# Windowed attention, gated linear attention and squared-ReLU feed-forward over prompt and sample

A Trainium2 kernel in Tile, and a series of changes to it. Each change is traced through the code, then its result is given.

The kernel runs an attention phase, a gated linear attention phase and a feed-forward phase; large products split each operand into a high and a low `F32R` part and issue three matmuls. Generators such as `decay` and `gla_tile` are tasks: `tick` resumes those whose due time has passed on `self.clock`, which `mm` and `tr` advance by estimated TensorE time, and `_resume` reads the clock before it runs a segment. `_pe` chains every TensorE instruction in the order of emission, while work on other engines may be reordered around waits. In `gla_phase`, `project` handles two prompt tiles at a time, with the 32-row sample tile added to half 0, and spawns one `gla_tile` per tile. Tiles alternate between the two `Qb` buffers by `cnt[0] % 2`, and the other working tiles take slots from small pools.

## The inputs

The reference program's inputs, by name, type and shape:

~~~text
x_prompt: float32 [1, 2048, 1024]
x_sample: float32 [1, 32, 1024]
cache_k: float32 [1, 1, 128, 2, 64]
cache_v: float32 [1, 1, 128, 2, 64]
state_gla: float32 [1, 1, 4, 64, 128]
g_mix: float32 [1, 1024]
w_in: float32 [1, 1024, 2320]
w_alpha: float32 [1, 16, 256]
b_alpha: float32 [1, 256]
g_q: float32 [1, 64]
g_k: float32 [1, 64]
sinks: float32 [1, 8]
g_gla_out: float32 [1, 128]
w_out: float32 [1, 1024, 1024]
g_ffn: float32 [1, 1024]
w_up: float32 [1, 1024, 4096]
w_down: float32 [1, 4096, 1024]
~~~

## The kernel

This version passes the check below. Parts that the changes do not touch are left out, as marked.

~~~python
from contextlib import ExitStack
import numpy as np
import concourse.bass as bass
import concourse.tile as tile
from concourse import mybir
from concourse._compat import with_exitstack
F32 = mybir.dt.float32
F32R = mybir.dt.float32r
I32 = mybir.dt.int32
AF = mybir.ActivationFunctionType
ALU = mybir.AluOpType
AX = mybir.AxisListType
PSUM = bass.MemoryType.PSUM
DRAM = bass.MemoryType.DRAM
NOSYNC = mybir.DependencyInfo(mybir.DependencyClass.NoSync, mybir.DependencyReason.DATA)
P = 128
D = 1024
KB = D // P
NT = 16
NS = 32
EPS = 1e-6
LEVELS = (64, 32, 16, 8, 4, 2, 1)
class Builder:
    def __init__(self, ctx, tc, a, o, nt=NT, ffn=True):
# ... lines 25 to 28 left out
        pool = lambda name, bufs, **kw: ctx.enter_context(tc.tile_pool(name=name, bufs=bufs, **kw))
# ... lines 30 to 38 left out
        dt = lambda shape, name: self.dram.tile(shape, F32, tag=name, name=name)
# ... lines 40 to 46 left out
    def rows(self, t):
        return NS if t == self.nt else P
    def x_src(self, t):
        return self.a["x_sample"] if t == self.nt else self.a["x_prompt"][t * P : (t + 1) * P, :]
    def y_dst(self, t):
        return self.o["y_sample"] if t == self.nt else self.o["y_prompt"][t * P : (t + 1) * P, :]
    def io_tile(self, name):
        return self.io.tile([P, D], F32, tag="io", name=name)
    def w_tile(self, name):
        return self.w.tile([P, 2048], F32R, tag="w", name=name)
    def tok_pair(self, name, n):
        return tuple(
            self.tok.tile([P, KB * 384], F32R, tag="tok", name=f"{name}{x}")[:, : KB * n].rearrange("p (k t) -> p k t", k=KB)
            for x in "hl"
        )
    def ps_m(self, name):
        return self.psm.tile([P, 512], F32, tag="mm", name=name)
    def ps_s(self, name):
        return self.pss.tile([P, 512], F32, tag="s2", name=name)
    def _pe(self, ins, ns):
        if self.last_pe is not None:
            self.tc.add_manual_dep(ins.ins, self.last_pe.ins.name, NOSYNC, reason="program order")
        self.last_pe = ins
        self.clock += ns
    def mm(self, out, lhsT, rhs, start, stop):
        n = 1
        for d in rhs.shape[1:]:
            n *= d
        m = 1
        for d in lhsT.shape[1:]:
            m *= d
        if rhs.dtype == F32R:
            ns = max(n / 2.4 + 2.5, 0.835 * m)
        else:
            ns = max(4 * n / 2.4 + 5, 2 * 0.835 * m)
        self._pe(self.T.matmul(out, lhsT, rhs, start=start, stop=stop), ns)
    def tr(self, out, in_):
        r = in_.shape[0]
        self._pe(self.T.transpose(out=out, in_=in_, identity=self.ident[:r, :r]), 109)
    def spawn(self, gen, delay=0):
        task = [self.clock + delay, self.seq, gen]
        self.seq += 1
        self.tasks.append(task)
        return task
    def _resume(self, task):
        try:
            task[0] = self.clock + next(task[2])
        except StopIteration:
            task[2] = None
            self.tasks.remove(task)
    def tick(self):
        while True:
            due = [t for t in self.tasks if t[0] <= self.clock]
            if not due:
                return
            self._resume(min(due, key=lambda t: (t[0], t[1])))
    def finish(self, *tasks):
        tasks = tasks or list(self.tasks)
        while any(t[2] is not None for t in tasks):
            t = min((t for t in self.tasks if any(t is x for x in tasks)), key=lambda t: (t[0], t[1]))
            self.clock = max(self.clock, t[0])
            self._resume(t)
    def mm3(self, ps, lh, ll, rh, rl, first, last):
        self.mm(ps, lh, rh, first, False)
        self.mm(ps, lh, rl, False, False)
        self.mm(ps, ll, rh, False, last)
    def gemm(self, ps, lh, ll, rh, rl):
        for kb in range(KB):
            self.mm3(ps, lh(kb), ll(kb), rh(kb), rl(kb), kb == 0, kb == KB - 1)
            if kb % 2:
                self.tick()
    def bcast_load(self, pool, src, n, name, tag=None):
        t = pool.tile([P, n], F32, tag=tag or name, name=name)
        self.Q.dma_start(t, src.broadcast_to([P, n]))
        return t
    def rsqrt(self, ms, r, n, name):
        V = self.V
        y = self.small.tile([P, 16], F32, tag="rsq_y", name=f"rsq_y_{name}")[:r, :n]
        q = self.small.tile([P, 16], F32, tag="rsq_q", name=f"rsq_q_{name}")[:r, :n]
        yi = y.bitcast(I32)
        V.tensor_scalar(out=yi, in0=ms.bitcast(I32), scalar1=1, scalar2=None, op0=ALU.logical_shift_right)
        V.tensor_scalar(out=yi, in0=yi, scalar1=-1, scalar2=0x5F3759DF, op0=ALU.mult, op1=ALU.add)
        for _ in range(3):
            V.tensor_tensor(out=q, in0=y, in1=y, op=ALU.mult)
            V.scalar_tensor_tensor(out=q, in0=q, scalar=-0.5, in1=ms, op0=ALU.mult, op1=ALU.mult)
            V.scalar_tensor_tensor(out=y, in0=q, scalar=1.5, in1=y, op0=ALU.add, op1=ALU.mult)
        return y
    def rms_rows(self, xt, xn, r, g, name):
        ss = self.small.tile([P, 1], F32, tag="ss", name=f"ss_{name}")[:r]
        self.S.activation(xn[:r], xt[:r], AF.Square, accum_out=ss)
        self.V.tensor_scalar(out=ss, in0=ss, scalar1=1.0 / D, scalar2=EPS, op0=ALU.mult, op1=ALU.add)
        rstd = self.rsqrt(ss, r, 1, name)
        self.V.scalar_tensor_tensor(out=xn[:r], in0=xt[:r], scalar=rstd, in1=g[:r], op0=ALU.mult, op1=ALU.mult)
    def transpose_split(self, xn, r, hi, lo, off, name):
        for half in range(2):
            pt = self.ps_s(f"pt_{name}_{half}").rearrange("p (k t) -> p k t", k=4)[:, :, :r]
            for k in range(4):
                kb = half * 4 + k
                self.tr(pt[:, k, :], xn[:r, kb * P : (kb + 1) * P])
            h = hi[:, half * 4 : half * 4 + 4, off : off + r]
            self.S.activation(h, pt, AF.Copy)
            self.V.tensor_tensor(
                out=lo[:, half * 4 : half * 4 + 4, off : off + r], in0=pt, in1=h.bitcast(F32), op=ALU.subtract
            )
    def split_weight(self, src, hi, lo, name, hi_eng="act", lo_eng="pool"):
        k, c = src.shape[1], src.shape[2]
        sv = self.io_tile(f"st_{name}")[:, : k * c].rearrange("p (k c) -> p k c", k=k)
        self.Q.dma_start(sv, src)
        if hi_eng == "act":
            self.S.activation(hi, sv, AF.Copy)
        else:
            self.V.tensor_copy(hi, sv)
        eng = self.G if lo_eng == "pool" else self.V
        eng.tensor_tensor(out=lo, in0=sv, in1=hi.bitcast(F32), op=ALU.subtract)
    def cols_pair(self, w, c0, name, engs=(("act", "pool"), ("act", "pool")), n=256, tiles=None):
        h, l = tiles or (self.w_tile(f"{name}h"), self.w_tile(f"{name}l"))
        h, l = (x[:, : KB * n].rearrange("p (k c) -> p k c", k=KB) for x in (h, l))
        for i, k in enumerate((0, 4)):
            ks = slice(k, k + 4)
            self.split_weight(w[:, ks, c0 : c0 + n], h[:, ks, :], l[:, ks, :], f"{name}{i}", *engs[i])
        return h, l
    def rows_pair(self, w, k0, name):
        h, l = self.w_tile(f"{name}h"), self.w_tile(f"{name}l")
        h, l = (x.rearrange("p (k c) -> p k c", k=2) for x in (h, l))
        for i in range(2):
            self.split_weight(w[:, k0 + i : k0 + i + 1, :], h[:, i : i + 1], l[:, i : i + 1], f"{name}{i}")
        return h, l
    def attention_phase(self):
# ... lines 175 to 177 left out
        with ExitStack() as ctx:
            wx = ctx.enter_context(tc.tile_pool(name="wx1a", bufs=1))
            wk = ctx.enter_context(tc.tile_pool(name="wk1a", bufs=2))
            c = ctx.enter_context(tc.tile_pool(name="c1a", bufs=1))
            fronts, nT, st = {}, {}, {}
            def load_x(t):
                xt = self.io_tile(f"x1a_{t}")
                Q.dma_start(xt[: self.rows(t)], self.x_src(t))
                return xt
# ... lines 187 to 211 left out
            wr = [
                self.cols_pair(w_in, 1792, "wr0", eng),
                self.cols_pair(
                    w_in, 2048, "wr1", eng, tiles=[wx.tile([P, 2048], F32R, tag=f"wr1{x}", name=f"wr1{x}") for x in "hl"]
                ),
            ]
            gq = c.tile([P, 1], F32, tag="gq", name="gq")
            gk = c.tile([P, 2, 64], F32, tag="gk", name="gk")
            snk = c.tile([P, 4], F32, tag="snk", name="snk")
            snks = c.tile([P, 2], F32, tag="snks", name="snks")
# ... lines 222 to 233 left out
            nsnk = c.tile([P, 4], F32, tag="nsnk", name="nsnk")
            nsnks = c.tile([P, 2], F32, tag="nsnks", name="nsnks")
            V.tensor_scalar(out=nsnk, in0=snk, scalar1=-1.0, scalar2=None, op0=ALU.mult)
            V.tensor_scalar(out=nsnks, in0=snks, scalar1=-1.0, scalar2=None, op0=ALU.mult)
            def token_gemm(ps, t, w):
                h, l, off = nT[t]
                ts = slice(off, off + self.rows(t))
                self.gemm(ps, lambda kb: h[:, kb, ts], lambda kb: l[:, kb, ts], lambda kb: w[0][:, kb, :], lambda kb: w[1][:, kb, :])
            def project_qkv(t):
                r = self.rows(t)
                qk = wk.tile([P, 5, 2, 64], F32, tag="qk", name=f"qk_{t}", bufs=3)
                sq = wk.tile([P, 5, 2, 64], F32, tag="sq", name=f"sq_{t}", bufs=1)
                v = wk.tile([P, P], F32, tag="v", name=f"v_{t}", bufs=4)
# ... lines 247 to 258 left out
                ss = self.small.tile([P, 10], F32, tag="ssqk", name=f"ssqk_{t}")[:r]
# ... lines 260 to 264 left out
                kn = wk.tile([P, P], F32, tag="kn", name=f"kn_{t}")
# ... lines 266 to 275 left out
            def project_gate(t):
                r = self.rows(t)
                rg = self.io_tile(f"rg_{t}")
                for b in range(2):
                    ps = self.ps_m(f"zr_{t}_{b}")[:r, :256]
                    token_gemm(ps, t, wr[b])
                    V.tensor_copy(rg[:r, b * 256 : (b + 1) * 256], ps)
                Q.dma_start(self.rgd[t], rg[:r, :512])
            def softmax_tail(rsum, negm, snk_b, n, name):
                es = self.small.tile([P, 8], F32, tag="es", name=f"es_{name}")[:, :n]
                V.tensor_tensor(out=es, in0=negm, in1=snk_b, op=ALU.add)
                S.activation(es, es, AF.Exp)
                V.tensor_tensor(out=es, in0=es, in1=rsum, op=ALU.add)
                V.reciprocal(es, es)
                return es
            def transposed_qk(t, qk, kn):
                r = self.rows(t)
                pt = self.ps_s(f"qTp_{t}").rearrange("p (j t) -> p j t", j=4)[:, :, :r]
                for j in range(4):
                    self.tr(pt[:, j], qk[:r, j].rearrange("p v d -> p (v d)"))
                pk = self.ps_s(f"kTp_{t}")[:, :r]
                self.tr(pk, kn[:r])
                return pt, pk
            def attend_sample(qk, kn, v):
                ck = wk.tile([P, P], F32, tag="ck", name="ck", bufs=1)
                cv = wk.tile([P, P], F32, tag="cv", name="cv", bufs=1)
# ... lines 302 to 305 left out
                qT = wk.tile([P, 4, NS], F32, tag="qTs", name="qTs", bufs=1)
                V.tensor_scalar(out=qT, in0=pt, scalar1=gq, scalar2=None, op0=ALU.mult)
                W = P + NS
                kS = wk.tile([P, W], F32, tag="kS", name="kS", bufs=1)
# ... lines 310 to 314 left out
                Pt = wk.tile([P, 2, W], F32, tag="Ps", name="P_s", bufs=1)
                negm = self.small.tile([P, 2], F32, tag="negm_s", name="negm_s", bufs=1)
                rsum = self.small.tile([P, 2], F32, tag="rsum_s", name="rsum_s", bufs=1)
                mx = self.small.tile([P, 2], F32, tag="mx_s", name="mx_s", bufs=1)
# ... lines 319 to 336 left out
                pB = wk.tile([P, 512], F32, tag="pB", name="pB_s")
                pA = wk.tile([P, 512], F32, tag="pA", name="pA_s")
# ... lines 339 to 350 left out
                aT = wk.tile([P, 4, P], F32, tag="aT", name="aT_s")
                S.activation(aT[:, :, :NS], o[:, :, :NS], AF.Copy)
                Q.dma_start(self.mixT[nt][:, 0:4, :], aT[:, :, :NS])
            def attend(t, qk, kn, v):
                yield 5500
                pt, pk = transposed_qk(t, qk, kn)
                qT = wk.tile([P, 2, 4, 64], F32, tag="qT", name=f"qT_{t}")
# ... lines 358 to 361 left out
                kW = wk.tile([P, 2 * P], F32, tag="kW", name=f"kW_{t}", bufs=3)
# ... lines 363 to 365 left out
                v2 = wk.tile([64, P], F32, tag="v2", name=f"v2_{t}", bufs=3)
                G.tensor_copy(v2, v[64:P, :])
                st[t] = (kW, v, v2)
                yield 1500
                negm = self.small.tile([P, 2, 4], F32, tag="negm", name=f"negm_{t}")
                rsum = self.small.tile([P, 2, 4], F32, tag="rsum", name=f"rsum_{t}")
                mx = self.small.tile([P, 2, 4], F32, tag="mx", name=f"mx_{t}")
                rds, Pc, parts = [], [], []
                for ch in range(2):
                    if t == 0:
                        parts.append([(v, 0, 64)] if ch == 0 else [(v, 0, P)])
                        k0 = P
                    elif ch == 0:
                        parts.append([(st[t - 1][1], 0, P), (v, P, 64)])
                        k0 = 0
                    else:
                        parts.append([(v, 64, P), (st[t - 1][2], 0, 64)])
                        k0 = 64
                    n = sum(p[2] for p in parts[ch])
                    Pt = wk.tile([P, 4, 192], F32, tag="P", name=f"P_{t}_{ch}", bufs=4)
                    Pc.append(Pt)
                    for kvh in range(2):
                        hp = slice(kvh * 64, kvh * 64 + 64)
# ... lines 389 to 396 left out
                        V.scalar_tensor_tensor(
                            out=negm[:, ch, us], in0=mx[:, ch, us], scalar=-0.125, in1=nsnk[:, us], op0=ALU.mult, op1=ALU.min
                        )
                        for jp in range(2):
# ... lines 401 to 405 left out
                    rd = softmax_tail(rsum[:, ch], negm[:, ch], snk, 4, f"{t}_{ch}")
                    (G if ch == 0 else V).tensor_tensor(
                        out=Pt[:, :, :n], in0=Pt[:, :, :n], in1=rd.unsqueeze(2).broadcast_to([P, 4, n]), op=ALU.mult
                    )
                    yield 2500
                yield 3500
                o = self.ps_s(f"O_{t}").rearrange("p (f t) -> p f t", f=4)
                for ch in range(2):
                    ops = []
                    for vt, a0, m in parts[ch]:
# ... lines 416 to 418 left out
                        pT = wk.tile([P, 512], F32, tag="pA" if m == P else "pB", name=f"pS_{t}_{ch}_{m}")
                        S.activation(pT[:m], pp[:m], AF.Copy)
                        ops.append((vt, m, pT[:m].rearrange("p (v jp jj t) -> p v jp jj t", v=2, jp=2, jj=2)))
                    yield 1500
                    for kvh in range(2):
                        cs = slice(kvh * 64, kvh * 64 + 64)
                        for jj in range(2):
                            out = o[jj * 64 : jj * 64 + 64, 2 * kvh : 2 * kvh + 2, ch * 64 : ch * 64 + 64]
                            for i, (vt, m, pv) in enumerate(ops):
                                self.mm(out, vt[:m, cs], pv[:, kvh, :, jj, :], i == 0, i == len(ops) - 1)
                aT = wk.tile([P, 4, P], F32, tag="aT", name=f"aT_{t}")
                S.activation(aT, o, AF.Copy)
                Q.dma_start(self.mixT[t][:, 0:4, :], aT)
            for g in [[nt]] + [[t, t + 1] for t in range(0, nt, 2)]:
                for t in g:
                    self.finish(fronts[t])
                    i = order.index(t)
                    if i + 1 < len(order) and order[i + 1] not in fronts:
                        fronts[order[i + 1]] = self.spawn(front(order[i + 1]))
                    z = project_qkv(t)
                    self.spawn(attend_sample(*z) if t == nt else attend(t, *z))
                    if t != nt - 2:
                        project_gate(t)
                    if t == nt - 1:
                        project_gate(t - 1)
            self.prepare_gla()
            self.finish()
    def prepare_gla(self):
        w_in = self.a["w_in"].rearrange("(k p) n -> p k n", p=P)
        eng = (("act", "pool"), ("dve", "dve"))
        tiles = [self.const.tile([P, KB * 16], F32R, tag=f"wca{x}", name=f"wca{x}") for x in "hl"]
        self.wca = self.cols_pair(w_in, 2304, "wca", eng, n=16, tiles=tiles)
        self.wqg = self.cols_pair(w_in, 768, "wqg", eng)
        self.wkg = self.cols_pair(w_in, 1024, "wkg", eng)
        self.wvg = [self.cols_pair(w_in, 1280 + 256 * b, f"wvg{b}", eng) for b in range(2)]
    def gla_phase(self):
        tc, a, V, S, G, Q = self.tc, self.a, self.V, self.S, self.G, self.Q
        nt = self.nt
        with ExitStack() as ctx:
            wk = ctx.enter_context(tc.tile_pool(name="wk1b", bufs=2))
            c = ctx.enter_context(tc.tile_pool(name="c1b", bufs=1))
            masks = c.tile([P, 7, 64], I32, tag="masks", name="masks")
            d0 = c.tile([P, 288], F32, tag="d0", name="d0")
            wal = c.tile([16, 256], F32, tag="wal", name="wal")
            bal = c.tile([P, 2], F32, tag="bal", name="bal")
            one = c.tile([P, 1], F32, tag="one", name="one")
            ones = c.tile([P, 2], F32, tag="ones", name="ones")
            Q.dma_start(wal, a["w_alpha"])
            Q.dma_start(bal, a["b_alpha"])
            Q.dma_start(d0, a["resets"])
            Q.dma_start(masks, a["masks"])
            ggla = self.bcast_load(c, a["g_gla_out"], P, "ggla")
            V.memset(one, 1.0)
            V.memset(ones, 0.0)
            V.memset(ones[:64, 0:1], 1.0)
            V.memset(ones[64:, 1:2], 1.0)
            St = {}
            for key in ("p", "s"):
                St[key] = c.tile([P, 2, 2, P], F32, tag=f"S{key}", name=f"S{key}")
                G.memset(St[key], 0.0)
            Qb = [c.tile([P, 7, 2, 2, 64], F32, tag=f"Qb{i}", name=f"Qb{i}") for i in range(2)]
            for x in Qb:
                G.memset(x, 0.0)
            for p in range(2):
                for hh in range(2):
                    Q.dma_start(St["s"][hh * 64 : hh * 64 + 64, p, hh, :], a["state_gla"][2 * p + hh])
            halves = [[2 * i, 2 * i + 1] for i in range(nt // 2)]
            halves[0] = halves[0] + [nt]
            nT, vg, vready, cnt = {}, {}, set(), [0]
            def load_tokens(h):
                nT[h] = self.tok_pair(f"nTb_{h}", 288)
                off = 0
                for t in halves[h]:
                    r = self.rows(t)
                    for x, src in zip(nT[h], self.nTd[t]):
                        Q.dma_start(x[:, :, off : off + r].bitcast(F32), src)
                    off += r
            def load_gate(t):
                r = self.rows(t)
                vg[t] = self.io_tile(f"vg_{t}")
                g = vg[t][:r, 512:]
                Q.dma_start(g, self.rgd[t])
                S.activation(g, g, AF.Silu)
                gv = g.rearrange("p (h v) -> p h v", h=4)
                G.tensor_tensor(out=gv, in0=gv, in1=ggla[:r].unsqueeze(1).broadcast_to([r, 4, P]), op=ALU.mult)
            def project(h):
                tiles = halves[h]
                N = sum(self.rows(t) for t in tiles)
                nh, nl = nT[h]
                rh, rl = (lambda kb: nh[:, kb, :N]), (lambda kb: nl[:, kb, :N])
                wca, wqg, wkg, wvg = self.wca, self.wqg, self.wkg, self.wvg
                ps = self.ps_m(f"zca_{h}")[:16, :N]
                self.gemm(ps, lambda kb: wca[0][:, kb, :], lambda kb: wca[1][:, kb, :], rh, rl)
                ca = wk.tile([16, 288], F32, tag="ca", name=f"ca_{h}", bufs=1)
                V.tensor_copy(ca[:, :N], ps)
                qg = wk.tile([P, 2, 288], F32, tag="qg", name=f"qg_{h}")
                kg = wk.tile([P, 2, 288], F32, tag="kg", name=f"kg_{h}")
                cc = wk.tile([P, 2, 288], F32, tag="cc", name=f"cc_{h}")
                la = wk.tile([P, 2, 288], F32, tag="la", name=f"la_{h}", bufs=1)
                def decay():
                    yield 1200
                    for p in range(2):
                        ps = self.ps_s(f"la_{h}_{p}")[:, :N]
                        self.mm(ps, wal[:, p * P : (p + 1) * P], ca[:, :N], True, True)
                        S.activation(la[:, p, :N], ps, AF.Abs, bias=bal[:, p : p + 1])
                        V.tensor_scalar(
                            out=cc[:, p, :N], in0=ps, scalar1=bal[:, p : p + 1], scalar2=0.0, op0=ALU.add, op1=ALU.min
                        )
                    S.activation(la[:, :, :N], la[:, :, :N], AF.Exp, scale=-1.0)
                    S.activation(la[:, :, :N], la[:, :, :N], AF.Ln, bias=one)
                    V.tensor_tensor(out=la[:, :, :N], in0=cc[:, :, :N], in1=la[:, :, :N], op=ALU.subtract)
                    for p in range(2):
                        V.tensor_tensor_scan(
                            out=cc[:, p, :N], data0=d0[:, :N], data1=la[:, p, :N], initial=0.0, op0=ALU.mult, op1=ALU.add
                        )
                dec = self.spawn(decay())
                for wt, dst, sc in ((wqg, qg, 0.125), (wkg, kg, 1.0)):
                    for p in range(2):
                        ps = self.ps_m(f"zqk_{h}_{p}_{sc}")[:, :N]
                        cols = slice(p * P, (p + 1) * P)
                        self.gemm(ps, lambda kb: wt[0][:, kb, cols], lambda kb: wt[1][:, kb, cols], rh, rl)
                        S.activation(dst[:, p, :N], ps, AF.Copy, scale=sc)
                self.finish(dec)
                off = 0
                for i, t in enumerate(tiles):
                    r = self.rows(t)
                    load_gate(t)
                    task = self.spawn(gla_tile(t, off, qg, kg, cc))
                    self.tick()
                    ts = slice(off, off + r)
                    for b in range(2):
                        ps = self.ps_m(f"zv_{t}_{b}")[:r, :256]
                        self.gemm(
                            ps, lambda kb: nh[:, kb, ts], lambda kb: nl[:, kb, ts], lambda kb: wvg[b][0][:, kb, :],
                            lambda kb: wvg[b][1][:, kb, :],
                        )
                        S.activation(vg[t][:r, b * 256 : (b + 1) * 256], ps, AF.Copy)
                    vready.add(t)
                    off += r
            def gla_tile(t, off, qg, kg, cc):
                L = self.rows(t)
                key = "s" if t == nt else "p"
                St_ = St[key]
                tk = slice(off, off + L)
                q, k, cv = qg[:, :, tk], kg[:, :, tk], cc[:, :, tk]
                lv = [m for m in LEVELS if m < L]
                NL = len(lv)
                first = key == "p" and t == 0
                Qt = Qb[cnt[0] % 2]
                cnt[0] += 1
                ec = wk.tile([P, 2, P], F32, tag="ec", name=f"ec_{t}")
                S.activation(ec[:, :, :L], cv, AF.Exp, scale=1.0 / 16)
                qk = wk.tile([P, 2, P], F32, tag="qkp", name=f"qkp_{t}", bufs=1)
                V.tensor_tensor(out=qk[:, :, :L], in0=q, in1=k, op=ALU.mult)
                if not first:
                    Qc = wk.tile([P, 2, P], F32, tag="Qc", name=f"Qc_{t}")
                    V.tensor_tensor(out=Qc[:, :, :L], in0=q, in1=ec[:, :, :L], op=ALU.mult)
                Es = []
                for gi, g_ in enumerate([list(range(0, 4)), list(range(4, NL + 1))]):
                    E = wk.tile([P, 4, 2, P], F32, tag="E", name=f"E_{t}_{gi}", bufs=3)
                    for s_, li in enumerate(g_):
                        ev = E[:, s_, :, :L]
                        if li == NL:
                            G.tensor_tensor(
                                out=ev, in0=cv[:, :, L - 1 : L].broadcast_to([P, 2, L]), in1=cv, op=ALU.subtract
                            )
                            continue
                        m = lv[li]
                        nb = L // (2 * m)
                        c5 = cv.rearrange("q p (n h m) -> q p n h m", h=2, m=m)
# ... lines 589 to 591 left out
                        G.tensor_tensor(out=e5[:, :, :, 1, :], in0=c5[:, :, :, 1, :], in1=ref, op=ALU.subtract)
                    n = len(g_)
                    S.activation(E[:, :n, :, :L], E[:, :n, :, :L], AF.Exp, scale=1.0 / 16)
                    for s_, li in enumerate(g_):
                        if li == NL:
                            continue
                        m = lv[li]
                        for hh in range(2):
                            hp = slice(hh * 64, hh * 64 + 64)
                            V.tensor_tensor(
                                out=Qt[hp, li, :, hh, : L // 2].rearrange("q p (n m) -> q p n m", m=m),
                                in0=q[hp].rearrange("q p (n h m) -> q p n h m", h=2, m=m)[:, :, :, 1, :],
                                in1=E[hp, s_, :, :L].rearrange("q p (n h m) -> q p n h m", h=2, m=m)[:, :, :, 1, :],
                                op=ALU.mult,
                            )
                    V.tensor_tensor(
                        out=E[:, :n, :, :L], in0=E[:, :n, :, :L], in1=k.unsqueeze(1).broadcast_to([P, n, 2, L]), op=ALU.mult
                    )
                    Es.append(E)
                yield 9000
                def K(li):
                    return Es[0][:, li] if li < 4 else Es[1][:, li - 4]
                AT = wk.tile([P, 4, P], F32, tag="AT", name=f"AT_{t}")
                ps = self.ps_s(f"dg_{t}")
                for p in range(2):
                    self.mm(ps[:L, 2 * p : 2 * p + 2], qk[:, p, :L], ones, True, True)
                dg = self.small.tile([P, 4], F32, tag="dg", name=f"dg_{t}")
                V.tensor_copy(dg[:L], ps[:L, :4])
                for hd in range(4):
                    S.activation(AT[:L, hd, :L], self.ident[:L, :L], AF.Copy, scale=dg[:L, hd : hd + 1])
                pk = self.ps_s(f"kdp_{t}")
                kd = K(NL)
                for p in range(2):
                    self.tr(pk[:L, p * P : (p + 1) * P], kd[:, p, :L])
                kdT = wk.tile([P, 256], F32, tag="kdT", name=f"kdT_{t}")
                S.activation(kdT[:L], pk[:L, :256], AF.Copy)
                for l0 in range(0, NL, 2):
                    ps = self.ps_s(f"A{l0}_{t}")
                    for li in range(l0, min(l0 + 2, NL)):
                        m = lv[li]
                        nb = L // (2 * m)
                        c0 = (li - l0) * 256
                        for p in range(2):
                            out = ps[:L, c0 + p * 128 : c0 + p * 128 + 128].rearrange("s (h x) -> s h x", h=2)
                            self.mm(out[:, :, : L // 2], K(li)[:, p, :L], Qt[:, li, p, :, : L // 2], True, True)
                        V.copy_predicated(
                            AT[:L, :, :L].rearrange("s a (n h m) -> s a n h m", h=2, m=m)[:, :, :, 1, :],
# ... lines 639 to 645 left out
                        )
                    yield 800
                while t not in vready:
                    yield 500
                v, g = vg[t][:, :512], vg[t][:, 512:]
                o = self.ps_s(f"go_{t}")
                for p in range(2):
                    if not first:
                        self.mm(
                            o[:L, p * 256 : p * 256 + 256], Qc[:, p, :L], St_[:, p].rearrange("k h v -> k (h v)"), True, False
                        )
                    for hh in range(2):
# ... lines 658 to 666 left out
                for p in range(2):
                    for hh in range(2):
                        hp = slice(hh * 64, hh * 64 + 64)
                        V.scalar_tensor_tensor(
                            out=St_[hp, p, hh, :], in0=St_[hp, p, hh, :], scalar=ec[hp, p, L - 1 : L], in1=ds[hp, p, hh, :],
                            op0=ALU.mult, op1=ALU.add,
                        )
                og = wk.tile([P, 512], F32, tag="og", name=f"og_{t}", bufs=1)
                S.activation(og[:L], o[:L], AF.Square)
                ss = self.small.tile([P, 4], F32, tag="ssg", name=f"ssg_{t}")[:L]
                V.reduce_sum(ss, og[:L].rearrange("p (h v) -> p h v", h=4), axis=AX.X)
                V.tensor_scalar(out=ss, in0=ss, scalar1=1.0 / P, scalar2=EPS, op0=ALU.mult, op1=ALU.add)
                rs = self.rsqrt(ss, L, 4, f"g{t}")
                for hd in range(4):
                    cs = slice(hd * P, (hd + 1) * P)
                    V.scalar_tensor_tensor(
                        out=og[:L, cs], in0=o[:L, cs], scalar=rs[:, hd : hd + 1], in1=g[:L, cs], op0=ALU.mult, op1=ALU.mult
                    )
                yield 7000
                pg = self.ps_s(f"gTp_{t}").rearrange("p (h t) -> p h t", h=4)[:, :, :L]
                for hd in range(4):
                    self.tr(pg[:, hd], og[:L, hd * P : (hd + 1) * P])
                gT = wk.tile([P, 4, P], F32, tag="gT", name=f"gT_{t}")
                S.activation(gT[:, :, :L], pg, AF.Copy)
                Q.dma_start(self.mixT[t][:, 4:8, :], gT[:, :, :L])
            load_tokens(0)
            for h in range(len(halves)):
                if h + 1 < len(halves):
                    load_tokens(h + 1)
                project(h)
            self.prepare_ffn()
            self.finish()
            for key, name in (("p", "s_prompt"), ("s", "s_sample")):
                for p in range(2):
                    for hh in range(2):
                        Q.dma_start(self.o[name][2 * p + hh], St[key][hh * 64 : hh * 64 + 64, p, hh, :])
    def load_wout(self, pi):
        w_out = self.a["w_out"].rearrange("(k p) n -> p k n", p=P)
        return [self.cols_pair(w_out, 256 * b, f"wo{pi}_{b}") for b in range(4)]
    def prepare_ffn(self):
        if not self.with_ffn:
            return
        self.gffn = self.bcast_load(self.const, self.a["g_ffn"], D, "gffn", tag="gvec")
        self.wo = self.load_wout(0)
    def ffn_phase(self, pieces):
        tc, a, V, S, G, Q = self.tc, self.a, self.V, self.S, self.G, self.Q
        with ExitStack() as ctx:
            wk = ctx.enter_context(tc.tile_pool(name="wk2", bufs=2))
            w_up = a["w_up"].rearrange("(k p) n -> p k n", p=P)
            w_dn = a["w_down"].rearrange("(k p) n -> p k n", p=P)
            NF = a["w_up"].shape[1] // 256
            wo = self.wo
            def load_mix(t):
                r = self.rows(t)
                m = self.io_tile(f"m_{t}")[:, : KB * r].rearrange("p (k t) -> p k t", k=KB)
                Q.dma_start(m, self.mixT[t])
                mh, ml = (
                    wk.tile([P, 1536], F32R, tag=f"u{x}", name=f"m{x}_{t}")[:, : KB * r].rearrange("p (k t) -> p k t", k=KB)
# ... lines 725 to 731 left out
            def hidden(t, y, hn, pair, off):
                r = self.rows(t)
                self.rms_rows(y, hn, r, self.gffn, f"h{t}")
                yield 5500
                self.transpose_split(hn, r, *pair, off, f"h{t}")
            for pi, groups in enumerate(pieces):
# ... lines 738 to 746 left out
                for i, t in enumerate(tiles):
# ... lines 748 to 751 left out
                    y = ys[t] = wk.tile([P, D], F32, tag="y", name=f"y_{t}", bufs=7)
# ... lines 753 to 759 left out
                def weights(b):
                    return self.cols_pair(w_up, 256 * b, f"wu{pi}_{b}"), self.rows_pair(w_dn, 2 * b, f"wd{pi}_{b}")
                yT = None
                nw = weights(0)
                for b in range(NF):
                    (uph, upl), (dnh, dnl) = nw
                    us = []
                    for gi, (g, fm) in enumerate(groups):
# ... lines 768 to 770 left out
                        uh, ul = (
                            wk.tile([P, 1536], F32R, tag=f"u{x}", name=f"u{x}_{pi}_{b}_{gi}", bufs=None)[:, : 2 * N].rearrange(
# ... lines 773 to 777 left out
                        for mi in range(2):
# ... lines 779 to 783 left out
                            rr = wk.tile([P, 384], F32, tag="rr", name=f"rr_{pi}_{b}_{gi}_{mi}")[:, :N]
                            S.activation(rr, ps, AF.Relu)
                            uhs = uh[:, mi, :]
                            S.activation(uhs, rr, AF.Square)
                            V.tensor_tensor(out=rr, in0=rr, in1=rr, op=ALU.mult)
                            V.tensor_tensor(out=ul[:, mi, :], in0=rr, in1=uhs.bitcast(F32), op=ALU.subtract)
                    if b + 1 < NF:
                        nw = weights(b + 1)
                    elif pi + 1 < len(pieces):
                        wo = self.load_wout(pi + 1)
                    for (uh, ul), (g, fm) in zip(us, groups):
                        N = sum(self.rows(t) for t in g)
                        if fm:
                            if b == 0:
                                yT = wk.tile([P, KB, N], F32, tag="yT", name=f"yT_{pi}", bufs=1)
                            for f in range(KB):
# ... lines 800 to 803 left out
                                if b == 0:
                                    S.activation(yT[:, f, :], ps, AF.Copy)
                                else:
                                    V.tensor_tensor(out=yT[:, f, :], in0=yT[:, f, :], in1=ps, op=ALU.add)
                            if b == NF - 1:
                                off = 0
                                for t in g:
                                    r = self.rows(t)
                                    for fh in range(2):
# ... lines 813 to 815 left out
                                        fs = slice(fh * 512, (fh + 1) * 512)
                                        V.tensor_tensor(out=ys[t][:r, fs], in0=ys[t][:r, fs], in1=ps, op=ALU.add)
                                    Q.dma_start(self.y_dst(t), ys[t][:r])
                                    off += r
                            continue
                        off = 0
                        for t in g:
                            r = self.rows(t)
                            for fh in range(2):
                                fs = slice(fh * 512, (fh + 1) * 512)
                                ps = self.ps_s(f"dn_{t}_{b}_{fh}")[:r]
                                for mi in range(2):
                                    self.mm3(
                                        ps, uh[:, mi, off : off + r], ul[:, mi, off : off + r], dnh[:, mi, fs], dnl[:, mi, fs], mi == 0, mi == 1
                                    )
                                V.tensor_tensor(out=ys[t][:r, fs], in0=ys[t][:r, fs], in1=ps, op=ALU.add)
                            if b == NF - 1:
                                Q.dma_start(self.y_dst(t), ys[t][:r])
                            off += r
    def build(self):
        a, nt = self.a, self.nt
        self.ident = self.const.tile([P, P], F32, tag="ident", name="ident")
        self.gmix = self.bcast_load(self.const, a["g_mix"], D, "gmix", tag="gvec")
# ... lines 839 to 841 left out
        if self.with_ffn:
            if nt == 16:
                pieces = [
                    [([0, 1, 2], False), ([3, 4, nt], True)],
                    [([5, 6, 7], False), ([8, 9], False)],
                    [([10, 11, 12], False), ([13, 14, 15], False)],
                ]
            else:
                pieces = [[([0, 1], False), (list(range(2, nt)) + [nt], True)]]
            self.ffn_phase(pieces)
@with_exitstack
def hybrid_kernel(ctx: ExitStack, tc: tile.TileContext, a, o, nt=NT, ffn=True):
    Builder(ctx, tc, a, o, nt, ffn).build()
def _arrays(inputs):
    A = {k: np.asarray(v) for k, v in inputs.items()}
    T = A["x_prompt"].shape[1]
    out = {
        "x_prompt": A["x_prompt"].reshape(T, D),
        "x_sample": A["x_sample"].reshape(NS, D),
        "cache_k": A["cache_k"].reshape(P, P),
        "cache_v": A["cache_v"].reshape(P, P),
# ... lines 863 to 875 left out
    }
    out["ident"] = np.eye(P, dtype=np.float32)
    s = np.arange(P)
    masks = np.zeros((P, 7, 64), np.int32)
    for i, m in enumerate(LEVELS):
        blk = np.arange(64) // m
        masks[:, i, :] = (s[:, None] // (2 * m) == blk[None, :]) & (s[:, None] % (2 * m) < m)
    out["masks"] = masks
    resets = np.ones((P, 288), np.float32)
    resets[:, ::P] = 0.0
    out["resets"] = resets
    return {k: np.ascontiguousarray(v) for k, v in out.items()}
_OUTS = {
    "y_prompt": (2048, D),
    "y_sample": (NS, D),
    "k_prompt": (P, P),
    "v_prompt": (P, P),
    "s_prompt": (4, 64, P),
    "k_sample": (NS, P),
    "v_sample": (NS, P),
    "s_sample": (4, 64, P),
}
_SHAPES = {
    "y_prompt": (1, 2048, D),
    "y_sample": (1, NS, D),
    "k_prompt": (1, 1, P, 2, 64),
    "v_prompt": (1, 1, P, 2, 64),
    "s_prompt": (1, 1, 4, 64, P),
    "k_sample": (1, 1, NS, 2, 64),
    "v_sample": (1, 1, NS, 2, 64),
    "s_sample": (1, 1, 4, 64, P),
}
def kernel(**inputs):
# ... lines 909 to 912 left out
    for name, arr in _arrays(inputs).items():
        arrays[f"in_{name}"] = arr
        a[name] = nc.dram_tensor(f"in_{name}", arr.shape, mybir.dt.from_np(arr.dtype), kind="ExternalInput").ap()
    for name, shape in _OUTS.items():
        o[name] = nc.dram_tensor(f"out_{name}", shape, F32, kind="ExternalOutput").ap()
    with tile.TileContext(nc) as tc:
        hybrid_kernel(tc, a, o)
    r = _run(nc, [arrays], core_ids=[0])
    return tuple(r.results[0][f"out_{name}"].reshape(_SHAPES[name]) for name in _OUTS)
~~~

## The check

Each version is built for the chip and then run in the instruction-level simulator with its race detector on. The run must end, and the outputs must be finite and agree with the reference within bounds. A version can fail by a data race (a PSUM bank conflict among them), a semaphore race, a deadlock, NaN or inf, wrong values, a read of memory that it has not written, or a refusal by the build. The simulator fills memory that was never written with NaN and refuses most reads of bytes that still belong to an earlier tile. Tile gives a tile its slot at its first write; tiles of one tag take their slots in the order in which the code first writes them, while other ready work may be reordered; a deadlock over slots is found when the kernel is built.

## Change 1, to the kernel above

~~~diff
--- before.py
+++ after.py
@@ -509,12 +509,12 @@
                 wca, wqg, wkg, wvg = self.wca, self.wqg, self.wkg, self.wvg
                 ps = self.ps_m(f"zca_{h}")[:16, :N]
                 self.gemm(ps, lambda kb: wca[0][:, kb, :], lambda kb: wca[1][:, kb, :], rh, rl)
-                ca = wk.tile([16, 288], F32, tag="ca", name=f"ca_{h}", bufs=1)
+                tmp = self.io_tile(f"la_{h}")
+                la, ca = tmp[:, :576].rearrange("p (q t) -> p q t", q=2), tmp[:16, 576:864]
                 V.tensor_copy(ca[:, :N], ps)
                 qg = wk.tile([P, 2, 288], F32, tag="qg", name=f"qg_{h}")
                 kg = wk.tile([P, 2, 288], F32, tag="kg", name=f"kg_{h}")
                 cc = wk.tile([P, 2, 288], F32, tag="cc", name=f"cc_{h}")
-                la = wk.tile([P, 2, 288], F32, tag="la", name=f"la_{h}", bufs=1)
                 def decay():
                     yield 1200
                     for p in range(2):
@@ -566,16 +566,16 @@
                 first = key == "p" and t == 0
                 Qt = Qb[cnt[0] % 2]
                 cnt[0] += 1
+                qk = wk.tile([P, 2, P], F32, tag="qkp", name=f"qkp_{t}", bufs=1)
+                V.tensor_tensor(out=qk[:, :, :L], in0=q, in1=k, op=ALU.mult)
                 ec = wk.tile([P, 2, P], F32, tag="ec", name=f"ec_{t}")
                 S.activation(ec[:, :, :L], cv, AF.Exp, scale=1.0 / 16)
-                qk = wk.tile([P, 2, P], F32, tag="qkp", name=f"qkp_{t}", bufs=1)
-                V.tensor_tensor(out=qk[:, :, :L], in0=q, in1=k, op=ALU.mult)
                 if not first:
                     Qc = wk.tile([P, 2, P], F32, tag="Qc", name=f"Qc_{t}")
                     V.tensor_tensor(out=Qc[:, :, :L], in0=q, in1=ec[:, :, :L], op=ALU.mult)
                 Es = []
                 for gi, g_ in enumerate([list(range(0, 4)), list(range(4, NL + 1))]):
-                    E = wk.tile([P, 4, 2, P], F32, tag="E", name=f"E_{t}_{gi}", bufs=3)
+                    E = wk.tile([P, 4, 2, P], F32, tag="E", name=f"E_{t}_{gi}", bufs=4)
                     for s_, li in enumerate(g_):
                         ev = E[:, s_, :, :L]
                         if li == NL:
~~~

The change moves `la` and `ca` from `wk` tiles into one `io` tile, computes `qk` before `ec` in `gla_tile`, and gives tag `E` four slots. Two things are to be checked: whether the `io` slot behind `tmp` can be obtained and released without a circular wait against the `vg` tiles, and whether each `qk` write can get the single `qkp` slot from the previous tile.

`V.tensor_copy(ca[:, :N], ps)` is the first write of `tmp`, and the scan in `decay` ends its use. `self.finish(dec)` emits that scan before the half's first `load_gate`, so releasing `tmp` needs no `vg` of its own half. When half 1 writes `tmp`, only the sample's `vg` may still have accesses to emit: tile 1's last reads are emitted during the sample's `zv` matmuls, and in later halves the second tile's during the `zca` matmuls. That makes two open `io` tiles, the same number as the two `vg` tiles open at a second `load_gate`. No wait points at work behind `tmp`.

The two `dg` matmuls read `qk`. Tile 1 starts 48 `zv` matmuls of 109.2 ns, 5240 ns, after tile 0, whose `dg` matmuls are due at 9000. Tile 1's `qk` write therefore waits for them. They need only tile 0's data, and `_pe` places them before tile 1's `dg`, due at 14240. Other VectorE work passes the waiting write, so the slot is handed on.

Verdict: it passes the check.

Result: the version passed the check.

## Change 2, to the kernel above

~~~diff
--- before.py
+++ after.py
@@ -619,6 +619,9 @@
                 V.tensor_copy(dg[:L], ps[:L, :4])
                 for hd in range(4):
                     S.activation(AT[:L, hd, :L], self.ident[:L, :L], AF.Copy, scale=dg[:L, hd : hd + 1])
+                yield 9000
+                def K(li):
+                    return Es[0][:, li] if li < 4 else Es[1][:, li - 4]
                 pk = self.ps_s(f"kdp_{t}")
                 kd = K(NL)
                 for p in range(2):
~~~

The change inserts a second `yield 9000` and a second definition of `K` in `gla_tile`, between the `AT` writes and the `kd` transposes. Two things are to be checked: whether each tile's matmuls read its `Qb` buffer before the tile two later writes it, and whether the three `E` slots can be released in time for the tiles in flight.

Tile 0 and the sample both get `Qb[0]`, since `halves[0]` is 0, 1, sample. Tile 0 resumes at the tick of 9170 ns, emits 428 ns of `dg` matmuls, and its `K` segment is now due at 18170. Tile 1's `zv` ends at 2 × 5240 + 428 = 10908, where the sample starts and emits its products into `Qt`. Tile 0's `K(li)` matmuls come after those writes and must wait for them, and would read the sample's queries.

The three `E` slots go to tile 0's two tiles and tile 1's first. Tile 1's second `E` is next in the tag, and the sample's first stands behind it. Tile 0's first is freed by its levels 0 to 3, its second by later levels, and tile 1's first by matmuls due after 23240. So tile 0's level-0 matmul waits for a sample product, the product for the sample's `E`, that for tile 1's second `E`, and that for the slot which this matmul must free. The deadlock is found at build, before the wrong queries could be read. The repeated `K` is identical and harmless.

Verdict: it deadlocks.

Result: the version deadlocked.

~~~text
DeadlockException: Deadlock detected!
Tile ec_16_5751 (needed by I-5752, InstActivation from kernel.py::570) is waiting for a slot of tag 'ec' of pool 'wk1b' (bufs=2); all of that tag's slots are held by ec_0_5549, ec_1_5644.
Tile E_1_1_5669 (needed by I-5670, InstTensorTensor from kernel.py::591) is waiting for a slot of tag 'E' of pool 'wk1b' (bufs=3); all of that tag's slots are held by E_0_0_5553, E_0_1_5572, E_1_0_5650.
Tile vg_4_6739 (needed by I-6740, InstDMACopy from kernel.py::500) is waiting for a slot of tag 'io' of pool 'io' (bufs=5); all of that tag's slots are held by vg_0_5545, vg_16_5747, vg_1_5640, vg_2_6223, vg_3_6320.
[cut]
~~~

## Change 3, on top of change 1

~~~diff
--- before.py
+++ after.py
@@ -458,7 +458,7 @@
             wk = ctx.enter_context(tc.tile_pool(name="wk1b", bufs=2))
             c = ctx.enter_context(tc.tile_pool(name="c1b", bufs=1))
             masks = c.tile([P, 7, 64], I32, tag="masks", name="masks")
-            d0 = c.tile([P, 288], F32, tag="d0", name="d0")
+            d0 = c.tile([P, 544], F32, tag="d0", name="d0")
             wal = c.tile([16, 256], F32, tag="wal", name="wal")
             bal = c.tile([P, 2], F32, tag="bal", name="bal")
             one = c.tile([P, 1], F32, tag="one", name="one")
@@ -483,8 +483,9 @@
                 for hh in range(2):
                     Q.dma_start(St["s"][hh * 64 : hh * 64 + 64, p, hh, :], a["state_gla"][2 * p + hh])
             halves = [[2 * i, 2 * i + 1] for i in range(nt // 2)]
-            halves[0] = halves[0] + [nt]
+            halves[0] = [nt] + halves[0]
             nT, vg, vready, cnt = {}, {}, set(), [0]
+            glas = []
             def load_tokens(h):
                 nT[h] = self.tok_pair(f"nTb_{h}", 288)
                 off = 0
@@ -506,6 +507,7 @@
                 N = sum(self.rows(t) for t in tiles)
                 nh, nl = nT[h]
                 rh, rl = (lambda kb: nh[:, kb, :N]), (lambda kb: nl[:, kb, :N])
+                resets = d0[:, :288] if h == 0 else d0[:, 288:]
                 wca, wqg, wkg, wvg = self.wca, self.wqg, self.wkg, self.wvg
                 ps = self.ps_m(f"zca_{h}")[:16, :N]
                 self.gemm(ps, lambda kb: wca[0][:, kb, :], lambda kb: wca[1][:, kb, :], rh, rl)
@@ -529,7 +531,7 @@
                     V.tensor_tensor(out=la[:, :, :N], in0=cc[:, :, :N], in1=la[:, :, :N], op=ALU.subtract)
                     for p in range(2):
                         V.tensor_tensor_scan(
-                            out=cc[:, p, :N], data0=d0[:, :N], data1=la[:, p, :N], initial=0.0, op0=ALU.mult, op1=ALU.add
+                            out=cc[:, p, :N], data0=resets, data1=la[:, p, :N], initial=0.0, op0=ALU.mult, op1=ALU.add
                         )
                 dec = self.spawn(decay())
                 for wt, dst, sc in ((wqg, qg, 0.125), (wkg, kg, 1.0)):
@@ -542,8 +544,10 @@
                 off = 0
                 for i, t in enumerate(tiles):
                     r = self.rows(t)
+                    if len(glas) > 1:
+                        self.finish(glas[-2])
                     load_gate(t)
-                    task = self.spawn(gla_tile(t, off, qg, kg, cc))
+                    glas.append(self.spawn(gla_tile(t, off, qg, kg, cc)))
                     self.tick()
                     ts = slice(off, off + r)
                     for b in range(2):
@@ -571,7 +575,7 @@
                 ec = wk.tile([P, 2, P], F32, tag="ec", name=f"ec_{t}")
                 S.activation(ec[:, :, :L], cv, AF.Exp, scale=1.0 / 16)
                 if not first:
-                    Qc = wk.tile([P, 2, P], F32, tag="Qc", name=f"Qc_{t}")
+                    Qc = wk.tile([P, 2, P], F32, tag="Qc", name=f"Qc_{t}", bufs=1)
                     V.tensor_tensor(out=Qc[:, :, :L], in0=q, in1=ec[:, :, :L], op=ALU.mult)
                 Es = []
                 for gi, g_ in enumerate([list(range(0, 4)), list(range(4, NL + 1))]):
@@ -619,6 +623,9 @@
                 V.tensor_copy(dg[:L], ps[:L, :4])
                 for hd in range(4):
                     S.activation(AT[:L, hd, :L], self.ident[:L, :L], AF.Copy, scale=dg[:L, hd : hd + 1])
+                yield 9000
+                def K(li):
+                    return Es[0][:, li] if li < 4 else Es[1][:, li - 4]
                 pk = self.ps_s(f"kdp_{t}")
                 kd = K(NL)
                 for p in range(2):
@@ -881,8 +888,8 @@
         blk = np.arange(64) // m
         masks[:, i, :] = (s[:, None] // (2 * m) == blk[None, :]) & (s[:, None] % (2 * m) < m)
     out["masks"] = masks
-    resets = np.ones((P, 288), np.float32)
-    resets[:, ::P] = 0.0
+    resets = np.ones((P, 544), np.float32)
+    resets[:, [0, NS, NS + P, 288, 288 + P]] = 0.0
     out["resets"] = resets
     return {k: np.ascontiguousarray(v) for k, v in out.items()}
 _OUTS = {
~~~

The change puts the sample tile first, widens `d0` for two reset patterns, finishes `glas[-2]` before each new tile, gives `Qc` one slot and adds a second yield. Two things are to be checked: whether a tile's `Qc` write can wait for the previous tile's reads without a deadlock, and whether the zeros and widths of `resets` match the tiles of every half.

Before a new tile starts, `self.finish(glas[-2])` runs the tile two back to its end; its `zv` matmuls are already emitted, so its `vready` loop ends. Only the previous tile can still hold `Qc`. The new `Qc` is written by VectorE and read by its own tile's `o` matmuls. The previous prompt tile started at least 5240 ns earlier, has the same yields, and `tick` takes the smallest due time, so its `o` matmuls stand first in the `_pe` chain. New-tile matmuls that may precede them read tokens, weights, `qk`, `E` and `Qt`, never `Qc`. Tile 0 has no `Qc`, and the sample is finished before tile 1 starts. No circle forms, and the same `finish` orders each `Qb` reuse.

Half 0 holds 32 + 128 + 128 = 288 columns, with tiles at 0, 32 and 160; the zeros `0, NS, NS + P` are those columns. Later halves use `d0[:, 288:]`, 256 columns of 544, where zeros 288 and 416 fall at 0 and 128. Both widths equal `N`, and `load_tokens` walks the same `halves[h]`.

Verdict: it passes the check.

Result: the version passed the check.

## Change 4, on top of change 3

~~~diff
--- before.py
+++ after.py
@@ -612,9 +612,7 @@
                         out=E[:, :n, :, :L], in0=E[:, :n, :, :L], in1=k.unsqueeze(1).broadcast_to([P, n, 2, L]), op=ALU.mult
                     )
                     Es.append(E)
-                yield 9000
-                def K(li):
-                    return Es[0][:, li] if li < 4 else Es[1][:, li - 4]
+                yield 3000
                 AT = wk.tile([P, 4, P], F32, tag="AT", name=f"AT_{t}")
                 ps = self.ps_s(f"dg_{t}")
                 for p in range(2):
~~~

The change replaces the first `yield 9000` and its copy of `K` in `gla_tile` with `yield 3000`, leaving the later yield and `K` in place. Two things are to be checked: whether the one `Qc` slot can pass between consecutive tiles without a circular wait, and whether the `AT` slots are free when the `dg` block is emitted earlier.

A new prompt tile's `Qc` write may wait for the previous tile's `o` matmuls. The previous tile was spawned at least 5240 ns earlier with the same yields, 3000, 9000 and the 800s, and both `tick` and `finish` pick the earliest due task of those they run, so its `o` matmuls are emitted first and `_pe` keeps that order. What the new tile may place before them is its `zv`, `dg`, `kd` and level matmuls, and none of these reads `Qc`. The write waits on VectorE while other VectorE work goes past it, so the slot passes without a circle.

`AT` has two slots. `self.finish(glas[-2])` stands before `load_gate(t)` and emits every access of the `AT` two tiles back before the new tile is spawned. The `dg` block, now 3000 after the start instead of 9000, still follows that call, so at most the previous and the new `AT` are open. The previous `dg` matmuls are emitted no later than the fifth tick of their own tile's `zv`, after 3275 of its 5240 ns, so the single `qkp` slot waits only on earlier work.

Verdict: it passes the check.

Result: the version passed the check.

## Change 5, on top of change 3

~~~diff
--- before.py
+++ after.py
@@ -575,11 +575,11 @@
                 ec = wk.tile([P, 2, P], F32, tag="ec", name=f"ec_{t}")
                 S.activation(ec[:, :, :L], cv, AF.Exp, scale=1.0 / 16)
                 if not first:
-                    Qc = wk.tile([P, 2, P], F32, tag="Qc", name=f"Qc_{t}", bufs=1)
+                    Qc = wk.tile([P, 2, P], F32, tag="Qc", name=f"Qc_{t}")
                     V.tensor_tensor(out=Qc[:, :, :L], in0=q, in1=ec[:, :, :L], op=ALU.mult)
                 Es = []
                 for gi, g_ in enumerate([list(range(0, 4)), list(range(4, NL + 1))]):
-                    E = wk.tile([P, 4, 2, P], F32, tag="E", name=f"E_{t}_{gi}", bufs=4)
+                    E = wk.tile([P, 4, 2, P], F32, tag="E", name=f"E_{t}_{gi}", bufs=3)
                     for s_, li in enumerate(g_):
                         ev = E[:, s_, :, :L]
                         if li == NL:
@@ -612,9 +612,7 @@
                         out=E[:, :n, :, :L], in0=E[:, :n, :, :L], in1=k.unsqueeze(1).broadcast_to([P, n, 2, L]), op=ALU.mult
                     )
                     Es.append(E)
-                yield 9000
-                def K(li):
-                    return Es[0][:, li] if li < 4 else Es[1][:, li - 4]
+                yield 3000
                 AT = wk.tile([P, 4, P], F32, tag="AT", name=f"AT_{t}")
                 ps = self.ps_s(f"dg_{t}")
                 for p in range(2):
~~~

The change returns `Qc` to two slots, reduces `E` from four slots to three, and replaces the first `yield 9000` and its `K` with `yield 3000`. Two things are to be checked: whether three `E` slots serve two overlapping tiles without a circular wait, and whether the single `qkp` slot is released by the `dg` matmuls when the next tile needs it.

`self.finish(glas[-2])` leaves only the previous and the new tile open, and each takes two `E` tiles. With three slots the new tile's second `E` waits for the previous tile's first, freed by that tile's matmuls for levels 0 to 3. Those are due at least 12000 ns after its start and read its own `E` and the other `Qb` buffer. Ahead of them in the `_pe` chain the new tile can have only `zv` and `dg` matmuls: `zv` reads tokens and weights, and `dg` reads `qk`, computed from `q` and `k` alone. The new tile's own level matmuls are due 9000 after its `dg` block and come behind. The slot is therefore freed by work that does not need it.

The previous tile's `dg` matmuls resume no later than the fifth tick of its own `zv`, after 5 × 655 = 3275 ns of those matmuls, while the next tile starts only after all 5240 ns of `zv`. When the next `qk` is written, the matmuls that release `qkp` are already emitted, and that wait points backward only.

Verdict: it passes the check.

Result: the version passed the check.

## Change 6, to the kernel above

~~~diff
--- before.py
+++ after.py
@@ -483,8 +483,9 @@
                 for hh in range(2):
                     Q.dma_start(St["s"][hh * 64 : hh * 64 + 64, p, hh, :], a["state_gla"][2 * p + hh])
             halves = [[2 * i, 2 * i + 1] for i in range(nt // 2)]
-            halves[0] = halves[0] + [nt]
+            halves[0] = [nt] + halves[0]
             nT, vg, vready, cnt = {}, {}, set(), [0]
+            glas = []
             def load_tokens(h):
                 nT[h] = self.tok_pair(f"nTb_{h}", 288)
                 off = 0
~~~

The change places the sample tile ahead of the two prompt tiles in `halves[0]` and adds an empty list `glas`. Two things are to be checked: whether the zeros in `d0` fall on the first column of each tile in the new order, and whether the `off` values of `load_tokens` and `project` select the same tokens for each tile.

`_arrays` sets `resets[:, ::P] = 0.0` over 288 columns, so the zeros of `d0` lie at 0, 128 and 256. The scan multiplies its running sum by `d0[:, :N]`, so the sum restarts only there. With the sample's 32 rows first, the half-0 tiles begin at columns 0, 32 and 160. The sample keeps its zero at column 0. Tile 0 starts from the sample's sum and is reset at its token 96; tile 1 starts from the sum of tile 0's last 32 tokens and is also reset at token 96.

`gla_tile` takes `cv[:, :, L - 1 : L]` minus `cv` and exponentiates it, and scales the state by `ec` at `L - 1`. Across token 96 these differences lose the decay gathered before the reset. Tile 1's `Qc` also carries the decay of tile 0's last tokens. Prompt values are wrong.

`load_tokens` and `project` both walk `halves[h]` and add `self.rows(t)`: offsets 0, 32 and 160 agree, so the tokens themselves are right. `glas` is never used in the diff. The failure is wrong values in `y_prompt`.

Verdict: it gives wrong values.

Result: the version gave wrong values.

~~~text
output 0 (1, 2048, 1024): relative error 3.888e-01 (under 2e-2 is asked for); farthest at (0, 158, 218): -397.5869140625 for 376.3188171386719
output 1 (1, 32, 1024): relative error 2.814e-06 (under 2e-2 is asked for); farthest at (0, 30, 114): -90.09516906738281 for -90.09721374511719
output 2 (1, 1, 128, 2, 64): relative error 3.380e-07 (under 2e-2 is asked for); farthest at (0, 0, 30, 1, 54): -1.6145498752593994 for -1.6145482063293457
output 3 (1, 1, 128, 2, 64): relative error 4.014e-07 (under 2e-2 is asked for); farthest at (0, 0, 62, 0, 4): -2.444352865219116 for -2.444350242614746
output 4 (1, 1, 4, 64, 128): relative error 2.417e-06 (under 2e-2 is asked for); farthest at (0, 0, 1, 20, 90): -6.99448299407959 for -6.994536399841309
[cut]
~~~

## Change 7, to the kernel above

~~~diff
--- before.py
+++ after.py
@@ -509,7 +509,8 @@
                 wca, wqg, wkg, wvg = self.wca, self.wqg, self.wkg, self.wvg
                 ps = self.ps_m(f"zca_{h}")[:16, :N]
                 self.gemm(ps, lambda kb: wca[0][:, kb, :], lambda kb: wca[1][:, kb, :], rh, rl)
-                ca = wk.tile([16, 288], F32, tag="ca", name=f"ca_{h}", bufs=1)
+                tmp = self.io_tile(f"la_{h}")
+                la, ca = tmp[:, :576].rearrange("p (q t) -> p q t", q=2), tmp[:16, 576:864]
                 V.tensor_copy(ca[:, :N], ps)
                 qg = wk.tile([P, 2, 288], F32, tag="qg", name=f"qg_{h}")
                 kg = wk.tile([P, 2, 288], F32, tag="kg", name=f"kg_{h}")
~~~

The change allocates an `io` tile `tmp`, takes `la` and `ca` as views of it, and drops the `wk` tile for `ca` while the later `wk` allocation of `la` stays. Two things are to be checked: whether the `la` that `decay` uses is written before it is read, and whether `tmp` gets and frees its `io` slot without a circular wait.

The line `la, ca = tmp[:, :576]...` binds `la` to a view of `tmp`, but `la = wk.tile([P, 2, 288], ...)` rebinds it before `decay` is spawned. The generator reads the name when it runs, so it uses the `wk` tile. There `S.activation(la[:, p, :N], ps, AF.Abs, ...)` writes both values of `p` before the `AF.Exp` pass reads `la[:, :, :N]`. The `tmp` view of `la` is neither written nor read.

`tmp` carries only `ca`: 16 partitions, columns 576 to 864 of 1024. `V.tensor_copy(ca[:, :N], ps)` writes the same `N` columns that the two matmuls with `wal` read, and `self.finish(dec)` emits those reads before the half's first `load_gate`. So its release waits for no `vg` of its half. When half 1 writes it, tile 1's last `vg` reads have been emitted during the sample's `zv`, which leaves the sample's `vg` and `tmp`, two open `io` tiles; two `vg` tiles are open anyway at a second `load_gate`. In later halves the last `vg` reads are emitted during `zca`, ahead of the copy. No circular wait arises.

Verdict: it passes the check.

Result: the version passed the check.
